# A change to a kernel

A Trainium2 kernel in raw Bass. Each change is traced through the code before it is run; then its result is given, and at the end why.

## The inputs

From the reference program:

~~~python
D_MODEL = 1024
BATCH = 1
SEQ = 256
DEPTH = 2
CHUNK = 64
N_MIXERS = 2
POOL_WINDOWS = (2, 4, 8, 16)
N_POOL_GROUPS = len(POOL_WINDOWS)
POOL_GROUP_DIM = D_MODEL // N_POOL_GROUPS
HEAD_DIM = 64
N_HEADS = D_MODEL // HEAD_DIM
Q_BLOCK = 128
D_FF_DENSE = ((8 * D_MODEL // 3 + 127) // 128) * 128
N_EXPERTS = 8
TOP_K = 2
D_FF_EXPERT = 7 * D_MODEL // 2
RMS_EPS = 1e-6
N_POOL_LAYERS = (DEPTH + 1) // 2
N_ATTN_LAYERS = DEPTH // 2
N_DENSE_LAYERS = (DEPTH + 1) // 2
N_MOE_LAYERS = DEPTH // 2
NEG_INF = -1e30
kernel_name = "hybrid_pool_fox_moe_trunk"
_drawn_inputs = setup_inputs
def setup_inputs(seed: int = 0) -> dict:
    key = jax.random.key(seed)
    ks = jax.random.split(key, 16)
    D, H = D_MODEL, N_HEADS
    def nrm(k, shape, fan_in):
        return jax.random.normal(k, shape, jnp.float32) * (fan_in ** -0.5)
    x = jax.random.normal(ks[0], (BATCH, SEQ, D), jnp.float32)
    norm_g = 1.0 + 0.05 * jax.random.normal(ks[1], (DEPTH, 4, D), jnp.float32)
    pool_w = nrm(ks[2], (N_POOL_LAYERS, N_POOL_GROUPS, POOL_GROUP_DIM, POOL_GROUP_DIM), POOL_GROUP_DIM)
    pool_scale = 1.0 + 0.1 * jax.random.normal(ks[3], (N_POOL_LAYERS, D), jnp.float32)
    attn_w_in = nrm(ks[4], (N_ATTN_LAYERS, D, 3 * D + H), D)
    attn_b_f = 3.0 + 0.5 * jax.random.normal(ks[5], (N_ATTN_LAYERS, H), jnp.float32)
    attn_w_out = nrm(ks[6], (N_ATTN_LAYERS, D, D), D)
    ffn_w_gate = nrm(ks[7], (N_DENSE_LAYERS, D, D_FF_DENSE), D)
    ffn_w_up = nrm(ks[8], (N_DENSE_LAYERS, D, D_FF_DENSE), D)
    ffn_w_down = nrm(ks[9], (N_DENSE_LAYERS, D_FF_DENSE, D), D_FF_DENSE)
    moe_w_router = nrm(ks[10], (N_MOE_LAYERS, D, N_EXPERTS), D)
    moe_w_gate = nrm(ks[11], (N_MOE_LAYERS, N_EXPERTS, D, D_FF_EXPERT), D)
    moe_w_up = nrm(ks[12], (N_MOE_LAYERS, N_EXPERTS, D, D_FF_EXPERT), D)
    moe_w_down = nrm(ks[13], (N_MOE_LAYERS, N_EXPERTS, D_FF_EXPERT, D), D_FF_EXPERT)
    return {"x": x, "norm_g": norm_g, "pool_w": pool_w, "pool_scale": pool_scale,
            "attn_w_in": attn_w_in, "attn_b_f": attn_b_f, "attn_w_out": attn_w_out,
            "ffn_w_gate": ffn_w_gate, "ffn_w_up": ffn_w_up, "ffn_w_down": ffn_w_down,
            "moe_w_router": moe_w_router, "moe_w_gate": moe_w_gate,
            "moe_w_up": moe_w_up, "moe_w_down": moe_w_down}
def setup_inputs(seed=0):
    import zlib
    import numpy as np
    out = dict(_drawn_inputs(seed))
    spreads = {}
    factors = {}
    for name, (base, spread) in spreads.items():
        noise = np.random.default_rng([zlib.crc32(name.encode()), seed]).standard_normal(out[name].shape)
        drawn = base * np.exp(spread * noise) if base else spread * noise
        out[name] = __import__('jax').numpy.asarray(drawn.astype(out[name].dtype))
    for name, factor in factors.items():
        out[name] = (out[name] * factor).astype(out[name].dtype)
    return out
~~~

## The kernel

This version passes the check below. Parts that the changes do not touch are left out, as marked.

~~~python
from contextlib import ExitStack
import numpy as np
import concourse.bass as bass
from concourse import mybir
P = 128
D = 1024
KB = D // P
T = 256
TB = T // P
HALF = 512
POOL_WINDOWS = (2, 4, 8, 16)
POOL_G = len(POOL_WINDOWS)
H = 16
HD = D // H
F_DENSE = 2816
FG = 256
N_FG = F_DENSE // FG
E = 8
F_EXP = 3584
N_EG = F_EXP // HALF
EPS = 1e-6
NEG_INF = -1e30
UNIT = 2048
RAW_SLOTS = 7
SPLIT_SLOTS = 3
# ... lines 26 to 28 left out
OUT_U0 = QK_U0 + H // 2
MOE_U0 = OUT_U0 + 4
ROUND_UNITS = 6 * N_EG
SELECT_STEPS = 11
X_ROUNDS = 3
C_IDENT = 0
C_TRI = 128
C_ONES = 256
C_TRIS = 384
C_MASK = 512
C_IOTA = 896
C_ALL = 1024
def select(eng, ops, chain, before, gpos, gpos_next, slots_step, gate, sel, sel2, gsel, consts, done, ALU):
    iota = consts[:, C_IOTA:C_IOTA + P]
    ops.tensor_tensor(gpos_next[:, :, :], gpos[:, :, :], slots_step[:, :, :], ALU.subtract).then_inc(chain, 1)
    n = 1
    for tb in range(TB):
        for i, to in enumerate((sel, sel2)):
            ops.tensor_scalar(to[:, tb, :], iota, gpos[:, tb, i:i + 1], None, ALU.is_equal).then_inc(chain, 1)
            n += 1
    eng.wait_ge(chain, before + n)
    for tb in range(TB):
        ops.tensor_tensor(gsel[:, tb, :], sel[:, tb, :], gate[:, tb, 0:1].to_broadcast([P, P]),
                          ALU.mult).then_inc(chain, 1)
        n += 1
    eng.wait_ge(chain, before + n)
    ops.tensor_tensor(sel[:, :, :], sel[:, :, :], sel2[:, :, :], ALU.add).then_inc(chain, 1)
    n += 1
    eng.wait_ge(chain, before + n)
    for tb in range(TB):
        ops.tensor_tensor(sel2[:, tb, :], sel2[:, tb, :], gate[:, tb, 1:2].to_broadcast([P, P]),
                          ALU.mult).then_inc(chain, 1)
        n += 1
    eng.wait_ge(chain, before + n)
    ops.tensor_tensor(gsel[:, :, :], gsel[:, :, :], sel2[:, :, :], ALU.add).then_inc(chain, 1)
    n += 1
    ops.tensor_scalar(gpos[:, :, :], gpos_next[:, :, :], 0.0, None, ALU.add).then_inc(done, 1)
    return n
def trunk(nc, x_d, norm_g, pool_w, pool_scale, w_in, b_f, w_out, ffn_gate, ffn_up, ffn_down,
# ... lines 68 to 72 left out
    ALU = mybir.AluOpType
    ACT = mybir.ActivationFunctionType
    AX = mybir.AxisListType
    with ExitStack() as ctx:
        def sb(name, shape, dt=f32):
            return ctx.enter_context(nc.sbuf_tensor(name, shape, dt))
        def sem(name):
            return ctx.enter_context(nc.semaphore(name))
# ... lines 81 to 84 left out
        xn = sb("xn", [P, TB, D])
        h_hi = sb("h_hi", [P, KB, T], f32r)
        h_lo = sb("h_lo", [P, KB, T], f32r)
        with nc.sbuf_tensor("o_hi", [P, KB, T], f32r) as o_hi:
# ... lines 89 to 91 left out
        consts = sb("consts", [P, C_ALL])
# ... lines 93 to 95 left out
        silu = sb("silu", [P, HALF])
# ... lines 97 to 103 left out
        with nc.sbuf_tensor("bands", [P, POOL_G, 3 * P], f32) as bands, \
                nc.sbuf_tensor("scale", [P, D], f32) as scale:
            pass
        with ExitStack() as attn:
            def sa(name, shape, dt=f32):
                return attn.enter_context(nc.sbuf_tensor(name, shape, dt))
            head_row = sa("head_row", [H, H, P])
            v = sa("v", [P, TB, D])
            qk = sa("qk", [P, 2 * T])
            logit = sa("logit", [P, 2, 3 * P])
            pT = sa("pT", [P, 2, 3 * P])
            o_lo = sa("o_lo", [P, KB, T], f32r)
# ... lines 116 to 124 left out
        sel = sb("sel", [P, TB, P])
        gsel = sb("gsel", [P, TB, P])
        gselT = sb("gselT", [P, T])
        sel2 = sb("sel2", [P, TB, P])
# ... lines 129 to 133 left out
        gate = sb("gate", [P, TB, 2])
# ... lines 135 to 140 left out
        gpos = sb("gpos", [P, TB, 2])
        gpos_next = sb("gpos_next", [P, TB, 2])
        slots_step = sb("slots_step", [P, TB, 2])
# ... lines 144 to 146 left out
        bank = [ctx.enter_context(nc.psum_tensor(f"bank{i}", [P, HALF], f32)) for i in range(8)]
        ident = consts[:, C_IDENT:C_IDENT + P]
# ... lines 149 to 152 left out
        x_in = [sem("x_in0"), sem("x_in1")]
        consts_in = sem("consts_in")
        bands_in = sem("bands_in")
        heads_in = sem("heads_in")
        small_in = sem("small_in")
        gain_first = [sem("gain_first0"), sem("gain_first1")]
        gain_in = [sem("gain_in0"), sem("gain_in1")]
# ... lines 160 to 162 left out
        xn_done = sem("xn_done")
        tr_done = sem("tr_done")
# ... lines 165 to 167 left out
        y_done = sem("y_done")
# ... lines 169 to 203 left out
        sel_done = sem("sel_done")
        gT_psum = sem("gT_psum")
        gT_done = sem("gT_done")
        he_psum = sem("he_psum")
        he_hi_done = sem("he_hi_done")
        he_lo_done = sem("he_lo_done")
        ye_act = sem("ye_act")
        ye_dve = sem("ye_dve")
        sc_psum = sem("sc_psum")
        acc_done = sem("acc_done")
        selc = sem("selc")
        pool_step = sem("pool_step")
        landed, on_slot = [], [0] * RAW_SLOTS
        for u in range(MOE_U0):
            on_slot[u % RAW_SLOTS] += 32 if QK_U0 <= u < OUT_U0 else 16
            landed.append(on_slot[u % RAW_SLOTS])
        landed += [on_slot[u % RAW_SLOTS] + 16 for u in (MOE_U0, MOE_U0 + 1)]
        def moe_landed(r, j):
            s = (MOE_U0 + j) % RAW_SLOTS
            return r * (16 * ROUND_UNITS // RAW_SLOTS) + (on_slot[s] + 16 * (j // RAW_SLOTS + 1))
        def u_gate(g):
            return FFN_U0 + (0 if g == 0 else 3 * g - 1 + 0)
        def u_up(g):
            return u_gate(g) + 1
        def u_down(g):
            return FFN_U0 + (3 * g + 4 if g < N_FG - 1 else 3 * g + 2)
        def j_gate(g):
            return 0 if g == 0 else 6 * g - 2
        def j_up(g):
            return j_gate(g) + 2
        def j_down(g):
            return 6 * g + 8 if g < N_EG - 1 else 6 * g + 4
        def sq_at(n, tb):
            if n == 0:
                return tb + 1
            if n == 7:
                return 20 + 2 * tb + 2
            before, pre = 2 + 6 * ((n - 1) // 2), n % 2 == 0
            if n in (3, 4):
                return before + (4 + tb + 1 if pre else 2 * tb + 2)
            return before + 3 * tb + (3 if pre else 2)
        def part(t, s, n):
            return t[:, s, :].rearrange("p (b n) -> p b n", n=n)
        def input_part(t, phase, b):
            if phase == 0:
                return t[:, 2 * b:2 * b + 2, :]
            return t[:, 4 * (b % 2):4 * (b % 2) + 4, (b // 2) * P:(b // 2 + 1) * P]
        def bank_blocks(phase, b):
            return bank[b][:, :].rearrange("p (b n) -> p b n", n=T if phase == 0 else P)
# ... lines 253 to 255 left out
            def rows(w, first, blocks, col, n):
                return w[first * P:(first + blocks) * P, col:col + n].rearrange("(b p) n -> p b n", p=P)
            def load(u, src, n):
                if u >= RAW_SLOTS:
                    sp.wait_ge(lo_ready, u - RAW_SLOTS + 1)
                sp.dma_start(part(raw, u % RAW_SLOTS, n), src).then_inc(raw_in[u % RAW_SLOTS], 16)
# ... lines 262 to 298 left out
                def load_e(j, src, n):
                    s = (MOE_U0 + j) % RAW_SLOTS
                    sp.wait_ge(lo_ready, r * ROUND_UNITS + (MOE_U0 + j - RAW_SLOTS + 1))
                    sp.dma_start(part(raw, s, n), src).then_inc(raw_in[s], 16)
# ... lines 303 to 325 left out
        def _(sc):
            def split_hi(slot, raw_slot, arrived, used):
                sc.wait_ge(raw_in[raw_slot], arrived)
                if used is not None:
                    sc.wait_ge(unit_used, used)
                nc.scalar.activation(w_hi[:, slot, :], raw[:, raw_slot, :], ACT.Copy).then_inc(hi_ready, 1)
            def hi(u):
                split_hi(u % SPLIT_SLOTS, u % RAW_SLOTS, landed[u],
                         u - SPLIT_SLOTS + 1 if u >= SPLIT_SLOTS else None)
            def squares(n, tb):
                if n:
                    sc.wait_ge(x_done, n - 2 + tb + 1)
                nc.scalar.activation(xn[:, tb, :], x[:, tb, :], ACT.Square,
                                     accum_out=sums[:, n, tb, 0:1]).then_inc(sq_done, 1)
            def post_squares(n, tb, source, ready, squared, after=None):
                sc.wait_ge(*ready)
                for half in range(2):
                    if half == 1 and after is not None:
                        sc.wait_ge(yg_done, after)
                    nc.scalar.activation(squared(tb, half), source(tb, half), ACT.Square,
                                         accum_out=sums[:, n, tb, half:half + 1]).then_inc(sq_done, 1)
            def in_xn(tb, half):
                return xn[:, tb, half * HALF:(half + 1) * HALF]
            def in_bank(tb, half):
                return bank[2 * tb + half][:, :]
            def in_y(tb, half):
                return y[:, tb, half * HALF:(half + 1) * HALF]
            def input_hi(phase, blocks=range(TB)):
                for b in [2 * tb + i for tb in blocks for i in range(2)]:
                    sc.wait_ge(tr_done, 4 * phase + b + 1)
                    nc.scalar.activation(input_part(h_hi, phase, b), bank_blocks(phase, b),
                                         ACT.Copy).then_inc(h_hi_done, 1)
# ... lines 358 to 361 left out
            input_hi(0)
            hi(1)
            hi(2)
            post_squares(1, 0, in_y, (y_done, 2), in_bank)
            squares(2, 0)
            post_squares(1, 1, in_y, (y_done, 4), in_bank)
            input_hi(1, [0])
            squares(2, 1)
            input_hi(1, [1])
# ... lines 371 to 373 left out
            def silu_group(q, used):
                sc.wait_ge(unit_used, used)
                if q is not None:
                    sc.wait_ge(act_done, q)
                nc.scalar.activation(silu[:, :], bank[0][:, :], ACT.Silu).then_inc(silu_done, 1)
            def aT_high(q):
                sc.wait_ge(aT_psum, q)
                nc.scalar.activation(aT_hi[:, :], bank[2][:, :],
                                     ACT.Copy).then_inc(aT_hi_done, 1)
# ... lines 383 to 398 left out
            def ffn_out(tb, half):
                return bank[4 + 2 * tb + half][:, :]
# ... lines 401 to 420 left out
            def pT_copy(j):
                for i in range(2):
                    sc.wait_ge(pT_psum, 2 * j + i + 1)
                    if j > 0:
                        sc.wait_ge(o_psum, j)
                    nc.scalar.activation(pT[:, i, :], bank[4 + i][:, 0:3 * P], ACT.Copy).then_inc(pT_done, 1)
            def out_hi(j):
                sc.wait_ge(o_psum, j + 1)
                nc.scalar.activation(o_hi[:, j, :], bank[6][:, 0:T], ACT.Copy).then_inc(o_hi_done, 1)
# ... lines 430 to 448 left out
            def attn_out(tb, half):
                return bank[(1, 2, 3, 7)[2 * tb + half]][:, :]
# ... lines 451 to 453 left out
            input_hi(3, [0])
            squares(6, 1)
            input_hi(3, [1])
            for j in range(2):
                hi(MOE_U0 + j)
            sc.wait_ge(gap_done, 1)
            nc.scalar.activation(gtmp[:, :, 1:2], gtmp[:, :, 0:1], ACT.Exp).then_inc(gexp_done, 1)
            def he_hi(r1):
                sc.wait_ge(he_psum, r1)
                for i in range(2):
                    nc.scalar.activation(h_hi[:, 4 * i:4 * i + 4, 0:P], bank_blocks(3, 6 + i),
                                         ACT.Copy).then_inc(he_hi_done, 1)
            he_hi(1)
            sc.wait_ge(rtab_done, 1)
            rounds = sc.value_load(rtab_i[0:1, 0:1], min_val=E, max_val=E + X_ROUNDS)
            with sc.Fori(0, rounds) as r:
                def hi_e(j):
                    split_hi((MOE_U0 + j) % SPLIT_SLOTS, (MOE_U0 + j) % RAW_SLOTS, moe_landed(r, j),
                             r * ROUND_UNITS + (MOE_U0 + j - SPLIT_SLOTS + 1))
                def used(j):
                    return r * ROUND_UNITS + (MOE_U0 + j + 1)
                q0 = r * N_EG + N_FG
                for j in range(2, 4):
                    hi_e(j)
                silu_group(q0, used(j_gate(0) + 1))
                for g in range(N_EG):
                    if g < N_EG - 1:
# ... lines 481 to 498 left out
                he_hi(r + 2)
                sc.wait_ge(unit_used, used(ROUND_UNITS - 1))
                nc.scalar.activation(ye[:, 0:HALF], bank[4][:, :], ACT.Copy).then_inc(ye_act, 1)
                with sc.If(r < rounds - 1):
                    hi_e(ROUND_UNITS + 1)
            for tb in range(TB):
                post_squares(7, tb, in_y, (acc_done, rounds * 4 + 2 * tb), in_bank)
        @block.vector
        def _(ve):
            steps = [0]
            def link(ins):
                steps[0] += 1
                ins.then_inc(dve, 1)
                ve.wait_ge(dve, steps[0])
            def split_lo(slot, raw_slot, ready):
                ve.wait_ge(hi_ready, ready)
                nc.vector.tensor_tensor(w_lo[:, slot, :], raw[:, raw_slot, :], w_hi[:, slot, :].bitcast(f32),
                                        ALU.subtract).then_inc(lo_ready, 1)
            def lo(u):
                split_lo(u % SPLIT_SLOTS, u % RAW_SLOTS, u + 1)
            def root(n, first, blocks=1):
                m, m4, r, t, p = (root_t[:, i, first:first + blocks] for i in range(5))
                total = sums[:, n, first:first + blocks, 0]
                ve.wait_ge(sq_done, sq_at(n, first + blocks - 1))
                if n % 2:
                    link(nc.vector.tensor_tensor(total, total, sums[:, n, first:first + blocks, 1], ALU.add))
                nc.vector.tensor_scalar(m4, total, 0.25 / D, 0.25 * EPS, ALU.mult, ALU.add)
                link(nc.vector.tensor_scalar(m, total, 1.0 / D, EPS, ALU.mult, ALU.add))
                link(nc.vector.tensor_scalar(r.bitcast(i32), m.bitcast(i32), -0.5, float(0x5F3759DF),
                                             ALU.mult, ALU.add))
                for scaled, op in ((m, "newton"), (m4, None)):
                    if blocks == 1:
                        link(nc.vector.scalar_tensor_tensor(t, r, scaled, r, ALU.mult, ALU.mult))
                    else:
                        link(nc.vector.tensor_tensor(t, r, r, ALU.mult))
                        link(nc.vector.tensor_tensor(t, t, scaled, ALU.mult))
                    if op:
                        link(nc.vector.scalar_tensor_tensor(r, t, -3.0, r, ALU.add, ALU.mult))
                link(nc.vector.tensor_scalar(p, t, -3.0 / 16, 5.0 / 8, ALU.mult, ALU.add))
                link(nc.vector.tensor_tensor(p, p, t, ALU.mult))
                link(nc.vector.scalar_tensor_tensor(rstd[:, n, first:first + blocks], p, -15.0 / 16, r,
                                                    ALU.add, ALU.mult))
            def gain_landed(n):
                if n < 2:
                    ve.wait_ge(gain_first[n], 16)
                else:
                    ve.wait_ge(gain_in[n % 2], 16 * (n // 2))
            def norm_x(n, tb):
                gain_landed(n)
                nc.vector.scalar_tensor_tensor(xn[:, tb, :], x[:, tb, :], rstd[:, n, tb:tb + 1],
                                               gain[:, n % 2, :], ALU.mult, ALU.mult).then_inc(xn_done, 1)
            def add_normed(n, tb, scaled):
                nc.vector.scalar_tensor_tensor(x[:, tb, :], scaled[:, tb, :], rstd[:, n, tb:tb + 1], x[:, tb, :],
                                               ALU.mult, ALU.add).then_inc(x_done, 1)
            def scale_bank(n, tb, to, source, ready, beside):
# ... lines 554 to 558 left out
                for half in (1, 0):
# ... lines 560 to 562 left out
                    nc.vector.tensor_tensor(to[:, tb, cols], source(tb, half), gain[:, n % 2, cols],
                                            ALU.mult).then_inc(yg_done, 1)
                yg[0] += 2
            def scaled_ready():
                ve.wait_ge(yg_done, yg[0])
            yg = [0]
            def input_lo(phase, blocks=range(TB)):
                for b in [2 * tb + i for tb in blocks for i in range(2)]:
                    ve.wait_ge(h_hi_done, 4 * phase + b + 1)
                    nc.vector.tensor_tensor(input_part(h_lo, phase, b), bank_blocks(phase, b),
                                            input_part(h_hi, phase, b).bitcast(f32),
                                            ALU.subtract).then_inc(h_lo_done, 1)
            root(0, 0)
            norm_x(0, 0)
            root(0, 1)
            norm_x(0, 1)
# ... lines 579 to 582 left out
            def pooled(tb):
                ve.wait_ge(*((y0_psum, 1), (unit_used, 1))[tb])
                for half in range(2):
                    cols = slice(half * HALF, (half + 1) * HALF)
                    nc.vector.tensor_tensor(y[:, tb, cols], bank[4 + 2 * tb + half][:, :], scale[:, cols],
                                            ALU.mult).then_inc(y_done, 1)
            def pooled_gain(tb):
                ve.wait_ge(y_done, 2 * tb + 2)
                nc.vector.tensor_tensor(xn[:, tb, :], y[:, tb, :], gain[:, 1, :], ALU.mult).then_inc(yg_done, 1)
                yg[0] += 1
# ... lines 593 to 614 left out
            def gated(q, used):
                ve.wait_ge(silu_done, q)
                ve.wait_ge(unit_used, used)
                ve.wait_ge(aT_psum, q - 1) if not isinstance(q, int) or q > 1 else None
                nc.vector.tensor_tensor(act[:, :], silu[:, :], bank[1][:, :], ALU.mult).then_inc(act_done, 1)
            def aT_low(q):
                ve.wait_ge(aT_hi_done, q)
                nc.vector.tensor_tensor(aT_lo[:, :], bank[2][:, :], aT_hi[:, :].bitcast(f32),
                                        ALU.subtract).then_inc(aT_lo_done, 1)
# ... lines 624 to 636 left out
            def ffn_out(tb, half):
                return bank[4 + 2 * tb + half][:, :]
# ... lines 639 to 664 left out
            def out_lo(j):
                ve.wait_ge(o_hi_done, j + 1)
                nc.vector.tensor_tensor(o_lo[:, j, :], bank[6][:, 0:T], o_hi[:, j, :].bitcast(f32),
                                        ALU.subtract).then_inc(o_lo_done, 1)
# ... lines 669 to 698 left out
            def attn_out(tb, half):
                return bank[(1, 2, 3, 7)[2 * tb + half]][:, :]
# ... lines 701 to 757 left out
                step = nc.vector.tensor_tensor(prod[:, :, i, :], m12[:, :, i, :], rank[:, :, :], ALU.mult)
            link(step)
            link(nc.vector.reduce_sum(gpos[:, :, :], prod[:, :, :, :], AX.X))
            select(ve, nc.vector, selc, 0, gpos, gpos_next, slots_step, gate, sel, sel2, gsel, consts,
                   sel_done, ALU)
            link(nc.vector.tensor_scalar(rtab[:, 0:1], ctab[0:1, 3, E - 1:E], float(E), None, ALU.add))
            for i in range(X_ROUNDS):
                link(nc.vector.tensor_scalar(ctab[0:1, 6, :], ctab[0:1, 3, :], float(i), None, ALU.is_le))
                link(nc.vector.reduce_sum(rtab[:, 1 + i:2 + i], ctab[0:1, 6, :], AX.X))
            link(nc.vector.tensor_scalar(rtab[:, 1:4], rtab[:, 1:4], float(E - 1), None, ALU.min))
            nc.vector.tensor_copy(rtab_i[:, :], rtab[:, :]).then_inc(rtab_done, 1)
            def he_lo(r1):
                for i in range(2):
                    ve.wait_ge(he_hi_done, r1 * 2 - (1 - i))
                    nc.vector.tensor_tensor(h_lo[:, 4 * i:4 * i + 4, 0:P], bank_blocks(3, 6 + i),
                                            h_hi[:, 4 * i:4 * i + 4, 0:P].bitcast(f32),
                                            ALU.subtract).then_inc(he_lo_done, 1)
            he_lo(1)
            for tb in range(TB):
                nc.vector.memset(y[:, tb, :], 0.0).then_inc(acc_done, 1)
            ve.wait_ge(rtab_done, 1)
            rounds = ve.value_load(rtab_i[0:1, 0:1], min_val=E, max_val=E + X_ROUNDS)
            with ve.Fori(0, rounds) as r:
                def lo_e(j):
                    split_lo((MOE_U0 + j) % SPLIT_SLOTS, (MOE_U0 + j) % RAW_SLOTS, r * ROUND_UNITS + (MOE_U0 + j + 1))
                def used(j):
                    return r * ROUND_UNITS + (MOE_U0 + j + 1)
                q0 = r * N_EG + N_FG
                for j in range(2, 6):
                    lo_e(j)
                gated(q0 + 1, used(j_up(0) + 1))
                for g in range(N_EG):
# ... lines 790 to 805 left out
                he_lo(r + 2)
                ve.wait_ge(unit_used, used(ROUND_UNITS - 1))
                nc.vector.tensor_copy(ye[:, HALF:D], bank[5][:, :]).then_inc(ye_dve, 1)
                with ve.If(r < rounds - 1):
                    lo_e(ROUND_UNITS + 1)
                ve.wait_ge(sc_psum, r + 1)
                ve.wait_ge(acc_done, r * 4 + 2)
                for tb in range(TB):
                    for half in range(2):
                        cols = slice(half * HALF, (half + 1) * HALF)
                        nc.vector.tensor_tensor(y[:, tb, cols], y[:, tb, cols], bank[4 + 2 * tb + half][:, :],
                                                ALU.add).then_inc(acc_done, 1)
            ve.wait_ge(acc_done, rounds * 4 + 2)
            gain_landed(7)
            for tb in range(TB):
                nc.vector.tensor_tensor(xn[:, tb, :], y[:, tb, :], gain[:, 1, :], ALU.mult).then_inc(yg_done, 1)
                yg[0] += 1
            root(7, 0, TB)
# ... lines 824 to 827 left out
        def _(pe):
            mm = nc.tensor.matmul
            def three(out, a_hi, a_lo, b_hi, b_lo, first, last):
                mm(out, a_hi, b_hi, start=first, stop=False)
                mm(out, a_hi, b_lo, start=False, stop=False)
                return mm(out, a_lo, b_hi, start=False, stop=last)
            def weights(u, n):
                s = u % SPLIT_SLOTS
                pe.wait_ge(lo_ready, u + 1)
                return part(w_hi, s, n), part(w_lo, s, n)
            def input_transposed(phase, tb):
                pe.wait_ge(xn_done, 2 * phase + tb + 1)
                for i in range(2):
                    for k in range(4):
                        c = (4 * i + k) * P
                        step = nc.tensor.transpose(bank[2 * tb + i][:, k * P:(k + 1) * P], xn[:, tb, c:c + P],
                                                   ident)
                    step.then_inc(tr_done, 1)
            def three_t(to, wide, n):
                for k in range(KB):
                    step = three(to, wide[:, k, 0:n], wide[:, k, n:2 * n], h_hi[:, k, :], h_lo[:, k, :],
                                 k == 0, k == KB - 1)
                return step
            pe.wait_ge(bands_in, 16)
            for tb in range(TB):
                pe.wait_ge(xn_done, tb + 1)
            for k in range(KB):
                at = bank[k // 2]
                c = (k % 2) * T
                mm(at[:, c:c + T], xn[:, 0, k * P:(k + 1) * P], bands[:, k // 2, 0:T], start=True, stop=False)
                step = mm(at[:, c + P:c + T], xn[:, 1, k * P:(k + 1) * P], bands[:, k // 2, T:T + P],
                          start=False, stop=True)
                if k % 2:
                    step.then_inc(tr_done, 1)
            pe.wait_ge(h_lo_done, 4)
            hi, lo = weights(0, FG)
            for tb in range(TB):
# ... lines 865 to 869 left out
                        step = three(to, h_hi[:, k, tok], h_lo[:, k, tok], hi[:, k, :], lo[:, k, :], i == 0, i == 1)
                step.then_inc((y0_psum, unit_used)[tb], 1)
            pe.wait_ge(consts_in, 16)
            def ffn_in(u, to, blocks=range(TB)):
                hi, lo = weights(u, FG)
                for tb in blocks:
                    tok = slice(tb * P, (tb + 1) * P)
                    for k in range(KB):
                        step = three(to[:, tb * FG:(tb + 1) * FG], h_hi[:, k, tok], h_lo[:, k, tok],
                                     hi[:, k, :], lo[:, k, :], k == 0, k == KB - 1)
                if TB - 1 in blocks:
                    step.then_inc(unit_used, 1)
            def transpose_act(q, sources):
                pe.wait_ge(act_done, q)
                pe.wait_ge(aT_lo_done, q - 1) if not isinstance(q, int) or q > 1 else None
                for i, source in enumerate(sources):
                    step = nc.tensor.transpose(bank[2][:, i * P:(i + 1) * P], source, ident)
                step.then_inc(aT_psum, 1)
# ... lines 888 to 912 left out
            def v_unit(i, blocks=range(TB)):
                hi, lo = weights(V_U0 + i, HALF)
                for tb in blocks:
                    tok = slice(tb * P, (tb + 1) * P)
                    for k in range(4):
                        kb = 4 * (i % 2) + k
                        step = three(bank[4 + 2 * (i // 2) + tb][:, :], h_hi[:, kb, tok], h_lo[:, kb, tok],
                                     hi[:, k, :], lo[:, k, :], kb == 0, kb == KB - 1)
                if TB - 1 in blocks:
                    step.then_inc(unit_used, 1)
            for tb in range(TB):
                input_transposed(2, tb)
                pe.wait_ge(h_lo_done, 2 * 4 + 2 * tb + 2)
                v_unit(0, [tb])
# ... lines 927 to 987 left out
                    step.then_inc(y0_psum, 1)
                if tb == 1:
                    step.then_inc(unit_used, 1)
            for tb in range(TB):
                input_transposed(3, tb)
            pe.wait_ge(h_lo_done, 4 * 4)
            three_t(bank[4][0:E, 0:T], wr2, E).then_inc(lgT_psum, 1)
            pe.wait_ge(lgT_done, 1)
# ... lines 996 to 1003 left out
            mm(bank[5][:, 2 * E:3 * E], ones, mboth[:, 0, :], start=True, stop=False)
            mm(bank[5][:, 2 * E:3 * E], ones, mboth[:, 1, :], start=False, stop=True).then_inc(rank_psum, 1)
            def gather(r1):
                pe.wait_ge(sel_done, r1)
                for k in range(KB):
                    for tb in range(TB):
                        step = mm(bank[6 + k // 4][:, (k % 4) * P:(k % 4 + 1) * P], xn[:, tb, k * P:(k + 1) * P],
                                  sel[:, tb, :], start=(tb == 0), stop=(tb == 1))
                step.then_inc(he_psum, 1)
            gather(1)
            pe.wait_ge(rtab_done, 1)
            rounds = pe.value_load(rtab_i[0:1, 0:1], min_val=E, max_val=E + X_ROUNDS)
            with pe.Fori(0, rounds) as r:
                def weights_e(j, n):
                    s = (MOE_U0 + j) % SPLIT_SLOTS
                    pe.wait_ge(lo_ready, r * ROUND_UNITS + (MOE_U0 + j + 1))
                    return part(w_hi, s, n), part(w_lo, s, n)
                def expert_in(j, to):
                    for i in range(2):
                        hi, lo = weights_e(j + i, HALF)
                        for k in range(4):
                            kb = 4 * i + k
                            step = three(to[:, :], h_hi[:, kb, 0:P], h_lo[:, kb, 0:P], hi[:, k, :], lo[:, k, :],
                                         kb == 0, kb == KB - 1)
                        step.then_inc(unit_used, 1)
                q0 = r * N_EG + N_FG
                pe.wait_ge(he_lo_done, r * 2 + 2)
                pe.wait_ge(silu_done, q0)
                expert_in(j_gate(0), bank[0])
                pe.wait_ge(act_done, q0)
                expert_in(j_up(0), bank[1])
                pe.wait_ge(sel_done, r + 1)
                for tb in range(TB):
                    step = nc.tensor.transpose(bank[3][:, tb * P:(tb + 1) * P], gsel[:, tb, :], ident)
# ... lines 1038 to 1061 left out
                pe.wait_ge(ye_act, r + 1)
                pe.wait_ge(ye_dve, r + 1)
                pe.wait_ge(gT_done, r + 1)
                pe.wait_ge(he_lo_done, r * 2 + 4)
                for tb in range(TB):
                    for half in range(2):
                        step = mm(bank[4 + 2 * tb + half][:, :], gselT[:, tb * P:(tb + 1) * P],
                                  ye[:, half * HALF:(half + 1) * HALF], start=True, stop=True)
                step.then_inc(sc_psum, 1)
        @block.gpsimd
        def _(po):
            free = {2: (xn_done, 2), 3: (x_done, 2), 4: (xn_done, 4), 5: (x_done, 4), 6: (xn_done, 6), 7: (x_done, 6)}
            for n in range(2, 8):
                po.wait_ge(*free[n])
                po.dma_start(gain[:, n % 2, :],
                             norm_g[n // 4, n % 4:n % 4 + 1, :].to_broadcast([P, D])).then_inc(gain_in[n % 2], 16)
                if n == 2:
                    po.wait_ge(y_done, 4)
                    po.dma_start(head_row[:, :, :], heads_d).then_inc(heads_in, 16)
            po.wait_ge(rtab_done, 1)
            rounds = po.value_load(rtab_i[0:1, 0:1], min_val=E, max_val=E + X_ROUNDS)
            with po.Fori(0, rounds) as r:
                po.wait_ge(gT_psum, r + 1)
                po.wait_ge(sel_done, r + 1)
                assert select(po, nc.gpsimd, pool_step, r * SELECT_STEPS, gpos, gpos_next, slots_step, gate, sel, sel2,
                              gsel, consts, sel_done, ALU) == SELECT_STEPS
_INS = ["x", "norm_g", "pool_w", "pool_scale", "attn_w_in", "attn_b_f", "attn_w_out", "ffn_w_gate", "ffn_w_up",
        "ffn_w_down", "moe_w_router", "moe_w_gate", "moe_w_up", "moe_w_down"]
def _constants():
    s, t = np.arange(P)[:, None], np.arange(P)[None, :]
    c = np.zeros((P, C_ALL), np.float32)
    c[:, C_IDENT:C_IDENT + P] = s == t
    c[:, C_TRI:C_TRI + P] = s <= t
    c[:, C_ONES:C_ONES + P] = 1
    c[:, C_TRIS:C_TRIS + P] = s < t
    causal = np.where(t <= s, 0, NEG_INF)
    c[:, C_MASK:C_MASK + P] = causal
    c[:, C_MASK + 2 * P:C_MASK + 3 * P] = causal
    c[:, C_IOTA:C_IOTA + P] = t
    tok = np.arange(T)
    bands = np.zeros((P, POOL_G, 3 * P), np.float32)
    for g, w in enumerate(POOL_WINDOWS):
        full = ((tok[:, None] <= tok[None, :]) & (tok[:, None] > tok[None, :] - w)) / np.minimum(tok + 1, w)[None, :]
        full = full - np.eye(T)
        bands[:, g, 0:T] = full[0:P]
        bands[:, g, T:] = full[P:, P:]
    heads = np.zeros((H, H, P), np.float32)
    for h in range(H):
        heads[h, h, :] = 1
    return {"consts": c, "bands": bands, "heads": heads}
def kernel(**inputs):
    import concourse.bacc as bacc
    from concourse.bass_utils import run_bass_kernel_spmd
    nc = bacc.Bacc("TRN2", target_bir_lowering=False, num_devices=1)
    arrays, args = {}, []
    for name, a in [(n, np.ascontiguousarray(inputs[n])) for n in _INS] + list(_constants().items()):
        arrays[f"in_{name}"] = a
        args.append(nc.dram_tensor(f"in_{name}", a.shape, mybir.dt.from_np(a.dtype), kind="ExternalInput").ap())
    args.append(nc.dram_tensor("out_x", (1, T, D), mybir.dt.float32, kind="ExternalOutput").ap())
    trunk(nc, *args)
    result = run_bass_kernel_spmd(nc, [arrays], core_ids=[0])
    return result.results[0]["out_x"]
~~~

## The check

Each version is built for the chip and then run in the instruction-level simulator with its race detector on. The run must end, and the outputs must be finite and agree with the reference within bounds. A version can fail by a data race, a semaphore race, a deadlock, NaN or inf, wrong values, a read of memory that it has not written, or a refusal by the build. The simulator fills memory that was never written with NaN and refuses most reads of bytes that still belong to an earlier tile.

## Change 1, to the kernel above

~~~diff
--- before.py
+++ after.py
@@ -29,7 +29,7 @@
 OUT_U0 = QK_U0 + H // 2
 MOE_U0 = OUT_U0 + 4
 ROUND_UNITS = 6 * N_EG
-SELECT_STEPS = 11
+SELECT_STEPS = 10
 X_ROUNDS = 3
 C_IDENT = 0
 C_TRI = 128
@@ -38,7 +38,10 @@
 C_MASK = 512
 C_IOTA = 896
 C_ALL = 1024
-def select(eng, ops, chain, before, gpos, gpos_next, slots_step, gate, sel, sel2, gsel, consts, done, ALU):
+WARM_START = 30
+WARM = (40, 30, 10, 20)
+def select(eng, ops, chain, before, gpos, gpos_next, slots_step, gate, sel, sel2, gsel, consts, ready,
+           ready_count, done, ALU):
     iota = consts[:, C_IOTA:C_IOTA + P]
     ops.tensor_tensor(gpos_next[:, :, :], gpos[:, :, :], slots_step[:, :, :], ALU.subtract).then_inc(chain, 1)
     n = 1
@@ -52,9 +55,8 @@
                           ALU.mult).then_inc(chain, 1)
         n += 1
     eng.wait_ge(chain, before + n)
-    ops.tensor_tensor(sel[:, :, :], sel[:, :, :], sel2[:, :, :], ALU.add).then_inc(chain, 1)
-    n += 1
-    eng.wait_ge(chain, before + n)
+    ops.tensor_tensor(sel[:, :, :], sel[:, :, :], sel2[:, :, :], ALU.add).then_inc(ready, 1)
+    eng.wait_ge(ready, ready_count)
     for tb in range(TB):
         ops.tensor_tensor(sel2[:, tb, :], sel2[:, tb, :], gate[:, tb, 1:2].to_broadcast([P, P]),
                           ALU.mult).then_inc(chain, 1)
@@ -153,6 +155,7 @@
         x_in = [sem("x_in0"), sem("x_in1")]
         consts_in = sem("consts_in")
         bands_in = sem("bands_in")
+        ones_done = sem("ones_done")
         heads_in = sem("heads_in")
         small_in = sem("small_in")
         gain_first = [sem("gain_first0"), sem("gain_first1")]
@@ -211,13 +214,13 @@
         ye_dve = sem("ye_dve")
         sc_psum = sem("sc_psum")
         acc_done = sem("acc_done")
-        selc = sem("selc")
+        sel_ready = sem("sel_ready")
         pool_step = sem("pool_step")
         landed, on_slot = [], [0] * RAW_SLOTS
         for u in range(MOE_U0):
             on_slot[u % RAW_SLOTS] += 32 if QK_U0 <= u < OUT_U0 else 16
             landed.append(on_slot[u % RAW_SLOTS])
-        landed += [on_slot[u % RAW_SLOTS] + 16 for u in (MOE_U0, MOE_U0 + 1)]
+        landed += [on_slot[u % RAW_SLOTS] + 16 for u in range(MOE_U0, MOE_U0 + SPLIT_SLOTS)]
         def moe_landed(r, j):
             s = (MOE_U0 + j) % RAW_SLOTS
             return r * (16 * ROUND_UNITS // RAW_SLOTS) + (on_slot[s] + 16 * (j // RAW_SLOTS + 1))
@@ -346,6 +349,8 @@
                                          accum_out=sums[:, n, tb, half:half + 1]).then_inc(sq_done, 1)
             def in_xn(tb, half):
                 return xn[:, tb, half * HALF:(half + 1) * HALF]
+            def in_v(tb, half):
+                return v[:, tb, half * HALF:(half + 1) * HALF]
             def in_bank(tb, half):
                 return bank[2 * tb + half][:, :]
             def in_y(tb, half):
@@ -362,9 +367,9 @@
             input_hi(0)
             hi(1)
             hi(2)
-            post_squares(1, 0, in_y, (y_done, 2), in_bank)
+            post_squares(1, 0, in_y, (y_done, 2), in_v)
             squares(2, 0)
-            post_squares(1, 1, in_y, (y_done, 4), in_bank)
+            post_squares(1, 1, in_y, (y_done, 4), in_v)
             input_hi(1, [0])
             squares(2, 1)
             input_hi(1, [1])
@@ -454,13 +459,13 @@
             input_hi(3, [0])
             squares(6, 1)
             input_hi(3, [1])
-            for j in range(2):
+            for j in range(3):
                 hi(MOE_U0 + j)
             sc.wait_ge(gap_done, 1)
             nc.scalar.activation(gtmp[:, :, 1:2], gtmp[:, :, 0:1], ACT.Exp).then_inc(gexp_done, 1)
             def he_hi(r1):
-                sc.wait_ge(he_psum, r1)
-                for i in range(2):
+                for i in range(2):
+                    sc.wait_ge(he_psum, r1 * 2 - (1 - i))
                     nc.scalar.activation(h_hi[:, 4 * i:4 * i + 4, 0:P], bank_blocks(3, 6 + i),
                                          ACT.Copy).then_inc(he_hi_done, 1)
             he_hi(1)
@@ -473,8 +478,7 @@
                 def used(j):
                     return r * ROUND_UNITS + (MOE_U0 + j + 1)
                 q0 = r * N_EG + N_FG
-                for j in range(2, 4):
-                    hi_e(j)
+                hi_e(3)
                 silu_group(q0, used(j_gate(0) + 1))
                 for g in range(N_EG):
                     if g < N_EG - 1:
@@ -501,6 +505,7 @@
                 nc.scalar.activation(ye[:, 0:HALF], bank[4][:, :], ACT.Copy).then_inc(ye_act, 1)
                 with sc.If(r < rounds - 1):
                     hi_e(ROUND_UNITS + 1)
+                    hi_e(ROUND_UNITS + 2)
             for tb in range(TB):
                 post_squares(7, tb, in_y, (acc_done, rounds * 4 + 2 * tb), in_bank)
         @block.vector
@@ -572,6 +577,7 @@
                     nc.vector.tensor_tensor(input_part(h_lo, phase, b), bank_blocks(phase, b),
                                             input_part(h_hi, phase, b).bitcast(f32),
                                             ALU.subtract).then_inc(h_lo_done, 1)
+            nc.vector.memset(silu[:, :], 1.0).then_inc(ones_done, 1)
             root(0, 0)
             norm_x(0, 0)
             root(0, 1)
@@ -758,8 +764,22 @@
                 step = nc.vector.tensor_tensor(prod[:, :, i, :], m12[:, :, i, :], rank[:, :, :], ALU.mult)
             link(step)
             link(nc.vector.reduce_sum(gpos[:, :, :], prod[:, :, :, :], AX.X))
-            select(ve, nc.vector, selc, 0, gpos, gpos_next, slots_step, gate, sel, sel2, gsel, consts,
-                   sel_done, ALU)
+            for tb in range(TB):
+                step = nc.vector.tensor_scalar(sel2[:, tb, :], iota, gpos[:, tb, 0:1], None, ALU.is_equal)
+            link(step)
+            for tb in range(TB):
+                nc.vector.scalar_tensor_tensor(sel[:, tb, :], iota, gpos[:, tb, 1:2], sel2[:, tb, :], ALU.is_equal,
+                                               ALU.add).then_inc(sel_ready, 1)
+            for tb in range(TB):
+                step = nc.vector.tensor_scalar(gsel[:, tb, :], iota, gpos[:, tb, 0:1], gate[:, tb, 0:1],
+                                               ALU.is_equal, ALU.mult)
+            ve.wait_ge(sel_ready, 2)
+            for tb in range(TB):
+                step = nc.vector.tensor_scalar(sel2[:, tb, :], iota, gpos[:, tb, 1:2], gate[:, tb, 1:2],
+                                               ALU.is_equal, ALU.mult)
+            link(step)
+            link(nc.vector.tensor_tensor(gsel[:, :, :], gsel[:, :, :], sel2[:, :, :], ALU.add))
+            nc.vector.tensor_scalar(gpos[:, :, :], gpos[:, :, :], float(-P), None, ALU.add).then_inc(sel_done, 1)
             link(nc.vector.tensor_scalar(rtab[:, 0:1], ctab[0:1, 3, E - 1:E], float(E), None, ALU.add))
             for i in range(X_ROUNDS):
                 link(nc.vector.tensor_scalar(ctab[0:1, 6, :], ctab[0:1, 3, :], float(i), None, ALU.is_le))
@@ -772,6 +792,7 @@
                     nc.vector.tensor_tensor(h_lo[:, 4 * i:4 * i + 4, 0:P], bank_blocks(3, 6 + i),
                                             h_hi[:, 4 * i:4 * i + 4, 0:P].bitcast(f32),
                                             ALU.subtract).then_inc(he_lo_done, 1)
+            lo(MOE_U0 + 2)
             he_lo(1)
             for tb in range(TB):
                 nc.vector.memset(y[:, tb, :], 0.0).then_inc(acc_done, 1)
@@ -783,7 +804,7 @@
                 def used(j):
                     return r * ROUND_UNITS + (MOE_U0 + j + 1)
                 q0 = r * N_EG + N_FG
-                for j in range(2, 6):
+                for j in range(3, 6):
                     lo_e(j)
                 gated(q0 + 1, used(j_up(0) + 1))
                 for g in range(N_EG):
@@ -808,9 +829,10 @@
                 nc.vector.tensor_copy(ye[:, HALF:D], bank[5][:, :]).then_inc(ye_dve, 1)
                 with ve.If(r < rounds - 1):
                     lo_e(ROUND_UNITS + 1)
-                ve.wait_ge(sc_psum, r + 1)
+                    lo_e(ROUND_UNITS + 2)
                 ve.wait_ge(acc_done, r * 4 + 2)
                 for tb in range(TB):
+                    ve.wait_ge(sc_psum, r * 2 + (tb + 1))
                     for half in range(2):
                         cols = slice(half * HALF, (half + 1) * HALF)
                         nc.vector.tensor_tensor(y[:, tb, cols], y[:, tb, cols], bank[4 + 2 * tb + half][:, :],
@@ -831,6 +853,9 @@
                 mm(out, a_hi, b_hi, start=first, stop=False)
                 mm(out, a_hi, b_lo, start=False, stop=False)
                 return mm(out, a_lo, b_hi, start=False, stop=last)
+            def keep_warm(n, source=ident):
+                for _ in range(n):
+                    mm(bank[0][:, 0:P], source, source, start=True, stop=True)
             def weights(u, n):
                 s = u % SPLIT_SLOTS
                 pe.wait_ge(lo_ready, u + 1)
@@ -848,17 +873,23 @@
                     step = three(to, wide[:, k, 0:n], wide[:, k, n:2 * n], h_hi[:, k, :], h_lo[:, k, :],
                                  k == 0, k == KB - 1)
                 return step
+            pe.wait_ge(ones_done, 1)
+            keep_warm(WARM_START, silu[:, 0:P])
             pe.wait_ge(bands_in, 16)
-            for tb in range(TB):
-                pe.wait_ge(xn_done, tb + 1)
-            for k in range(KB):
-                at = bank[k // 2]
-                c = (k % 2) * T
-                mm(at[:, c:c + T], xn[:, 0, k * P:(k + 1) * P], bands[:, k // 2, 0:T], start=True, stop=False)
-                step = mm(at[:, c + P:c + T], xn[:, 1, k * P:(k + 1) * P], bands[:, k // 2, T:T + P],
-                          start=False, stop=True)
-                if k % 2:
-                    step.then_inc(tr_done, 1)
+            pe.wait_ge(xn_done, 1)
+            def pool_first(k):
+                mm(bank[k // 2][:, (k % 2) * T:(k % 2 + 1) * T], xn[:, 0, k * P:(k + 1) * P], bands[:, k // 2, 0:T],
+                   start=True, stop=False)
+            def pool_second(k):
+                return mm(bank[k // 2][:, (k % 2) * T + P:(k % 2 + 1) * T], xn[:, 1, k * P:(k + 1) * P],
+                          bands[:, k // 2, T:T + P], start=False, stop=True)
+            for k in range(0, KB, 2):
+                pool_first(k)
+            pe.wait_ge(xn_done, 2)
+            for k in range(0, KB, 2):
+                pool_second(k)
+                pool_first(k + 1)
+                pool_second(k + 1).then_inc(tr_done, 1)
             pe.wait_ge(h_lo_done, 4)
             hi, lo = weights(0, FG)
             for tb in range(TB):
@@ -870,6 +901,7 @@
                         step = three(to, h_hi[:, k, tok], h_lo[:, k, tok], hi[:, k, :], lo[:, k, :], i == 0, i == 1)
                 step.then_inc((y0_psum, unit_used)[tb], 1)
             pe.wait_ge(consts_in, 16)
+            keep_warm(WARM[0])
             def ffn_in(u, to, blocks=range(TB)):
                 hi, lo = weights(u, FG)
                 for tb in blocks:
@@ -920,6 +952,7 @@
                                      hi[:, k, :], lo[:, k, :], kb == 0, kb == KB - 1)
                 if TB - 1 in blocks:
                     step.then_inc(unit_used, 1)
+            keep_warm(WARM[1])
             for tb in range(TB):
                 input_transposed(2, tb)
                 pe.wait_ge(h_lo_done, 2 * 4 + 2 * tb + 2)
@@ -988,8 +1021,9 @@
                     step.then_inc(y0_psum, 1)
                 if tb == 1:
                     step.then_inc(unit_used, 1)
-            for tb in range(TB):
-                input_transposed(3, tb)
+            keep_warm(WARM[2])
+            input_transposed(3, 0)
+            input_transposed(3, 1)
             pe.wait_ge(h_lo_done, 4 * 4)
             three_t(bank[4][0:E, 0:T], wr2, E).then_inc(lgT_psum, 1)
             pe.wait_ge(lgT_done, 1)
@@ -1004,12 +1038,14 @@
             mm(bank[5][:, 2 * E:3 * E], ones, mboth[:, 0, :], start=True, stop=False)
             mm(bank[5][:, 2 * E:3 * E], ones, mboth[:, 1, :], start=False, stop=True).then_inc(rank_psum, 1)
             def gather(r1):
-                pe.wait_ge(sel_done, r1)
+                pe.wait_ge(sel_ready, r1 + 1)
                 for k in range(KB):
                     for tb in range(TB):
                         step = mm(bank[6 + k // 4][:, (k % 4) * P:(k % 4 + 1) * P], xn[:, tb, k * P:(k + 1) * P],
                                   sel[:, tb, :], start=(tb == 0), stop=(tb == 1))
-                step.then_inc(he_psum, 1)
+                    if k % 4 == 3:
+                        step.then_inc(he_psum, 1)
+            keep_warm(WARM[3])
             gather(1)
             pe.wait_ge(rtab_done, 1)
             rounds = pe.value_load(rtab_i[0:1, 0:1], min_val=E, max_val=E + X_ROUNDS)
@@ -1018,8 +1054,10 @@
                     s = (MOE_U0 + j) % SPLIT_SLOTS
                     pe.wait_ge(lo_ready, r * ROUND_UNITS + (MOE_U0 + j + 1))
                     return part(w_hi, s, n), part(w_lo, s, n)
-                def expert_in(j, to):
+                def expert_in(j, to, tokens=None):
                     for i in range(2):
+                        if tokens is not None:
+                            pe.wait_ge(he_lo_done, tokens + i)
                         hi, lo = weights_e(j + i, HALF)
                         for k in range(4):
                             kb = 4 * i + k
@@ -1027,9 +1065,8 @@
                                          kb == 0, kb == KB - 1)
                         step.then_inc(unit_used, 1)
                 q0 = r * N_EG + N_FG
-                pe.wait_ge(he_lo_done, r * 2 + 2)
                 pe.wait_ge(silu_done, q0)
-                expert_in(j_gate(0), bank[0])
+                expert_in(j_gate(0), bank[0], r * 2 + 1)
                 pe.wait_ge(act_done, q0)
                 expert_in(j_up(0), bank[1])
                 pe.wait_ge(sel_done, r + 1)
@@ -1062,12 +1099,13 @@
                 pe.wait_ge(ye_act, r + 1)
                 pe.wait_ge(ye_dve, r + 1)
                 pe.wait_ge(gT_done, r + 1)
-                pe.wait_ge(he_lo_done, r * 2 + 4)
                 for tb in range(TB):
+                    if tb == 1:
+                        pe.wait_ge(he_lo_done, r * 2 + 4)
                     for half in range(2):
                         step = mm(bank[4 + 2 * tb + half][:, :], gselT[:, tb * P:(tb + 1) * P],
                                   ye[:, half * HALF:(half + 1) * HALF], start=True, stop=True)
-                step.then_inc(sc_psum, 1)
+                    step.then_inc(sc_psum, 1)
         @block.gpsimd
         def _(po):
             free = {2: (xn_done, 2), 3: (x_done, 2), 4: (xn_done, 4), 5: (x_done, 4), 6: (xn_done, 6), 7: (x_done, 6)}
@@ -1084,7 +1122,7 @@
                 po.wait_ge(gT_psum, r + 1)
                 po.wait_ge(sel_done, r + 1)
                 assert select(po, nc.gpsimd, pool_step, r * SELECT_STEPS, gpos, gpos_next, slots_step, gate, sel, sel2,
-                              gsel, consts, sel_done, ALU) == SELECT_STEPS
+                              gsel, consts, sel_ready, r + 3, sel_done, ALU) == SELECT_STEPS
 _INS = ["x", "norm_g", "pool_w", "pool_scale", "attn_w_in", "attn_b_f", "attn_w_out", "ffn_w_gate", "ffn_w_up",
         "ffn_w_down", "moe_w_router", "moe_w_gate", "moe_w_up", "moe_w_down"]
 def _constants():
~~~

### Trace

1. The diff, hunk by hunk.
- `SELECT_STEPS` goes from 11 to 10, and `WARM_START` and `WARM` are new.
- In `select`, the `sel` add now increments `ready`, and the wait moves to `ready`.
- New semaphores are `ones_done` and `sel_ready`, and `selc` goes. `landed` gains one more unit.
- ACT: `in_v` is new, and `post_squares(1, tb, ...)` writes `v` instead of banks 0 to 3. The third MoE unit is split early. `he_hi` waits per half. `hi_e(ROUND_UNITS + 2)` is added.
- DVE: `silu` is set to 1.0. The first selection is inlined with a -P step. `lo(MOE_U0 + 2)` and `lo_e(ROUND_UNITS + 2)` are added. `sc_psum` is waited for per token block.
- PE: `keep_warm` writes bank 0 in five places. Pool matmuls are reordered. `gather` waits for `sel_ready` and increments `he_psum` twice. `expert_in` waits per half. `sc_psum` is incremented twice a round.
- Pool passes `sel_ready, r + 3`.

2. `select` counts on Pool. The chain takes 1 + 4 = 5, then 2 gate products make 7, then 2 more make 9, and the last `gsel` add makes 10, so the assert holds. The removed wait followed the `sel` add. It is replaced by `eng.wait_ge(ready, ready_count)`, which still holds `sel2`'s overwrite behind the add that reads it.

3. `sel_ready` values. DVE adds 2. Pool in trip 0 takes it to 3 and waits for 3; trip 1 goes to 4. `gather(1)` waits for 2 and `gather(r + 2)` for r + 3. Could Pool's increment satisfy DVE's wait for 2? Pool first does `po.wait_ge(sel_done, r + 1)`, and DVE's `sel_done` increment follows its own `ve.wait_ge(sel_ready, 2)`. Could Pool overwrite `sel` under `gather(1)`? Pool waits for `gT_psum`, which the PE posts after that gather, and matmuls complete in program order.

4. The inlined selection on DVE. `sel2` is linked before `scalar_tensor_tensor` reads it, and `sel_ready` 2 precedes its overwrite. The `gsel` add follows a link. The in-place `gpos` update follows linked readers. The -P step agrees with a 128-entry `iota`. `slots_step`'s fill is left out, as is any binding of the name `iota` in `trunk`: `select` binds its own, and lines 149 to 152 are not printed. That stays a residual build risk.

5. Reordered pool matmuls. For bank 0 the order is `pool_first(0)`, `pool_second(0)`, `pool_first(1)`, `pool_second(1)`. The Trainium skill's PSUM page states that a first matmul clears written-bits over the whole bank. `pool_first(1)` comes after group 0 has ended, so no open sum loses its bits.

6. `keep_warm` and bank 0. At the start, `ones_done` covers `silu` and bank 0 is new. For `WARM[0]`, the PE has passed `pe.wait_ge(h_lo_done, 4)`, so ACT and DVE have read bank 0. The old scratch `in_bank` would have put ACT in banks 0 to 3 here, which explains the move to `v`. Before `WARM[1]` and `WARM[2]` some readers of bank 0 lie in left-out lines. `WARM[3]` comes after `h_lo_done` 16.

7. The new destination `v`. Who else owns those bytes? `bands` and `scale` are entered in a `with ... pass` and freed, and `attn` is allocated immediately after at the same base. Per-partition bytes from that base:
- `bands`: 4 * 384 * 4 = 6144, at 0 to 6144.
- `scale`: 1024 * 4 = 4096, at 6144 to 10240.
- `head_row`: 16 * 128 * 4 = 8192, at 0 to 8192. Its 16 partitions still reserve the bytes on all 128.
- `v`: 2 * 1024 * 4 = 8192, at 8192 to 16384.

So `v[:, 0, 0:512]`, at 8192 to 10240, is exactly `scale[:, 512:1024]`. The aliasing is also visible in Pool's `po.wait_ge(y_done, 4)` before the DMA into `head_row`: that load waits until every `pooled` read of `scale` has ended.

8. Does anything hold ACT's write behind the last read of `scale`? ACT runs `post_squares(1, 0, in_y, (y_done, 2), in_v)`. `y_done` 2 is reached when `pooled(0)` finishes its two halves. Half 0 then writes `in_v(0, 0)`, which is `v[:, 0, 0:512]`.
`pooled(1)` still has to run: it waits for `(unit_used, 1)`, then half 1 reads `scale[:, 512:1024]` and increments `y_done` to 4. In the printed lines ACT's earlier waits are `h_hi` inputs, weight splits and `y_done` 2, and none depends on `pooled(1)`. `after` is `None`, so no `yg_done` wait enters. The next call, for tb = 1, does wait for `y_done` 4, but the overlapping write belongs to tb = 0.
DVE's order cannot help: whether `pooled(1)` is next or later, its reads follow the increment that releases ACT. This is a write and a read of the same SBUF bytes, and nothing holds the write behind the read. If ACT wins, `y[:, 1, 512:1024]` is scaled by squares of `y`, so values may be wrong as well.
The old destination, banks 0 to 3, did not touch these bytes.

9. Early MoE split. `hi(MOE_U0 + 2)` waits for `unit_used` MOE_U0, which the attention units supply. `moe_landed(r, 44)` gives 16 * 7 = 112 above the base, equal to the next round's j = 2: 96 + 16. The loops start at 3, so no unit is split twice.

10. The MoE halves. `he_psum` runs 1, 2 for `he_hi(1)` and 3, 4 for `he_hi(2)`. `expert_in(..., r * 2 + 1)` waits for 1 then 2 and reads blocks 0 to 3 then 4 to 7. `sc_psum` is 2r + 1 and 2r + 2. The `sc_psum` matmuls rewrite banks 6 and 7 only past `he_lo_done` r * 2 + 4, and banks 4 and 5 past `ye_act` and `ye_dve`.

11. Weighing. The selection, round counters and pool order hold in the printed lines. Step 8's write is not held behind the read on any schedule, since no path leads from `pooled(1)`'s read of `scale` to ACT's write of `v`, and it comes early, in the pooling layer. Wrong values are a possible consequence, but the detector should report the conflict first. The unprinted `iota` is the main other route to failure. The forecast is a data race between ACT's `v` write and DVE's `scale` read.

Verdict before the run: it fails with a data race (chance of passing: 8 in 100).

### Result

The version read memory that it had not written, or went out of bounds.

~~~text
RuntimeError: Attempt to read data for sbuf tensor scale (id: 29) accessed memory that's potentially conflicting with
  - v (line 111, 
~~~

## Trying a fix

Steps 7 and 8 found this: `scale` and `v` (line 111) in the message are the pair whose shared bytes `in_v(0, 0)` writes before `pooled(1)` reads. The message is cut after that line number. Scratch must avoid freed SBUF and bank 0; banks 4 to 7 satisfy both.

~~~diff
--- before.py
+++ after.py
@@ -350,6 +350,6 @@
             def in_xn(tb, half):
                 return xn[:, tb, half * HALF:(half + 1) * HALF]
-            def in_v(tb, half):
-                return v[:, tb, half * HALF:(half + 1) * HALF]
+            def in_pooled(tb, half):
+                return bank[4 + 2 * tb + half][:, :]
             def in_bank(tb, half):
                 return bank[2 * tb + half][:, :]
@@ -368,7 +368,7 @@
             hi(1)
             hi(2)
-            post_squares(1, 0, in_y, (y_done, 2), in_v)
+            post_squares(1, 0, in_y, (y_done, 2), in_pooled)
             squares(2, 0)
-            post_squares(1, 1, in_y, (y_done, 4), in_v)
+            post_squares(1, 1, in_y, (y_done, 4), in_pooled)
             input_hi(1, [0])
             squares(2, 1)
~~~

`y_done` 2 ends the reads of banks 4 and 5, and `y_done` 4 those of banks 6 and 7. The PE's next writes there likely follow the phase 1 transposes, which wait through `sq_done`, `x_done` and `xn_done`. No wait or count changes, so no deadlock is added. Left-out readers of bank 0 around `WARM[1]` and `WARM[2]`, and the name `iota`, could still show a hidden fault. Chance of passing: 84 in 100.

The patched version passed the check.

The pass confirms that the squares no longer need `v`'s bytes and that banks 4 to 7 serve in the simulator; the patched version was not run on a chip. It cures the fault, adds no wait and keeps the squares off `keep_warm`'s bank 0. "Scratch must avoid freed SBUF" is too strong: `v[:, 1, :]` starts at 12288, past `scale`. That the PE's next writes come later was a guess at left-out lines.

## Why change 1 failed

The deciding rule is in the printed check: the simulator "refuses most reads of bytes that still belong to an earlier tile". Here the read went through `scale`, and by the message the bytes conflicted with `v`, the tensor allocated later over them. In the passing kernel the squares went to `in_bank`, so this early write did not exist.

A chip would be exposed too: nothing printed orders the ACT write behind the DVE read, and the Trainium skill's overview of the architecture says that engines synchronize only through semaphores. Not run.

The trace in hindsight. Steps 7 and 8 reached the cause. Step 11 failed: "the detector should report the conflict first". It took the pair as unordered without checking whether the read is ordered behind the write.

The printed check lists a refused read of another tensor's bytes apart from a data race; the overlap alone is no fault. The printed order pointed to the write coming first. ACT is released as soon as `pooled(0)` posts `y_done` 2, while DVE must still pass `unit_used` 1 and run half 0 of `pooled(1)` before it reads `scale[:, 512:1024]`. The write coming first was therefore the likelier sequence, though the printed code fixes no timing.

Step 11 also called the unprinted `iota` "the main other route to failure". The patched version keeps those lines and passed, so `iota` was no build fault.

To carry over. When a change moves scratch output into a tensor allocated over freed ones, add up the byte ranges and check that the new write is ordered behind the last read of the freed bytes that it overlaps. If a wait orders that read behind the write, weigh a refused read ahead of a reported race.
